# A change to a kernel

A Trainium2 kernel in raw Bass. Each change is traced through the code before it is run; then its result is given, and at the end why.

## The inputs

From the reference program:

~~~python
D_MODEL = 1024
BATCH = 1
SEQ = 256
DEPTH = 2
N_MIXERS = 2
N_GLA_LAYERS = (DEPTH + 1) // 2
N_SB_LAYERS = DEPTH // 2
D_FF = 2816
EPS = 1e-6
GLA_HEADS = 4
GLA_DK = D_MODEL // 2
GLA_DV = D_MODEL
GLA_HK = GLA_DK // GLA_HEADS
GLA_HV = GLA_DV // GLA_HEADS
GLA_GATE_RANK = 16
GLA_GATE_TAU = 16.0
GLA_CHUNK = 64
GLA_IN_COLS = GLA_DK + GLA_DK + GLA_DV + GLA_DV + GLA_GATE_RANK
SB_HEADS = 16
SB_HD = D_MODEL // SB_HEADS
SB_QBLOCK = 128
SB_IN_COLS = 3 * D_MODEL
DEPTH_2 = 1
D_MIX = D_MODEL
D_CONV = D_MIX // 2
D_ATTN = D_MIX - D_CONV
CONV_WIDTH = 3
CONV_GROUPS = 8
HEAD_DIM = 64
V_DIM = 2 * HEAD_DIM
N_HEADS = D_ATTN // V_DIM
Q_WIDTH = N_HEADS * 2 * HEAD_DIM
D_IN = 3 * D_CONV + 2 * Q_WIDTH + N_HEADS * V_DIM
Q_BLOCK = 128
N_EXPERT_GROUPS = 4
EXPERTS_PER_GROUP = 8
TOP_K = 2
D_EXPERT = D_MODEL // 2
_drawn_inputs = setup_inputs
def setup_inputs(seed=0):
    out = dict(first_inputs(seed))
    for name, value in second_inputs(seed + 1).items():
        if name != "x":
            out[name + "_2"] = value
    return out
def setup_inputs(seed=0):
    import zlib
    import numpy as np
    out = dict(_drawn_inputs(seed))
    spreads = {}
    factors = {'conv_out_g_2': 12.511,
     'q_norm_g_2': 4.094,
     'k_norm_g_2': 4.936,
     'lambda_k2_2': 3.907,
     'attn_subln_g_2': 13.408,
     'lambda_q1_2': 2.948,
     'ffn_norm_g_2': 5.352}
    for name, (base, spread) in spreads.items():
        noise = np.random.default_rng([zlib.crc32(name.encode()), seed]).standard_normal(out[name].shape)
        drawn = base * np.exp(spread * noise) if base else spread * noise
        out[name] = __import__('jax').numpy.asarray(drawn.astype(out[name].dtype))
    for name, factor in factors.items():
        out[name] = (out[name] * factor).astype(out[name].dtype)
    return out
~~~

## The kernel

This version passes the check below. Parts that the changes do not touch are left out, as marked.

~~~python
from contextlib import ExitStack
import numpy as np
import concourse.bass as bass
from concourse import mybir
F32 = mybir.dt.float32
F32R = mybir.dt.float32r
I32 = mybir.dt.int32
U32 = mybir.dt.uint32
ALU = mybir.AluOpType
ACT = mybir.ActivationFunctionType
AX = mybir.AxisListType.X
P = 128
TOKENS = 256
TT = TOKENS // P
D = 1024
KD = D // P
EPS = 1e-6
BANK = 512
SLOT = 2048
RING = 3
D_FF = 2816
CHUNK = 256
# ... lines 23 to 28 left out
GLA_HEADS, GLA_K, GLA_V, GLA_RANK = 4, 128, 256, 16
# ... lines 30 to 32 left out
SB_HEADS, SB_HD = 16, 64
GROUP = 4
SB_GROUPS = SB_HEADS // GROUP
DA_HEADS, DA_HD, DA_V = 4, 64, 128
# ... lines 37 to 40 left out
GROUPS, PER_GROUP, EXPERTS = 4, 8, 32
D_EXP = 512
SLOTS = 64
# ... lines 44 to 50 stand in the diff
                  ("ffn2", FFN_PIECES), ("sb_in", IN_PIECES), ("sb_out", OUT_PIECES), ("ffn3", FFN_PIECES),
                  ("mix_in", IN_PIECES), ("mix_out", OUT_PIECES), ("experts", 0)]:
    FIRST_PIECE[_name] = _at
    _at += _n
STOP = None
def build(nc, t, out):
    ctx = ExitStack()
    with ctx:
        def sb(name, shape, dt=F32):
            return ctx.enter_context(nc.sbuf_tensor(name, shape, dt))
        def sem(name):
            return ctx.enter_context(nc.semaphore(name))
        raw = sb("raw", [P, RING, SLOT])
        high = sb("high", [P, RING, SLOT], F32R)
        low = sb("low", [P, RING, SLOT], F32R)
        hT_high = sb("hT_high", [P, KD, TOKENS], F32R)
        hT_low = sb("hT_low", [P, KD, TOKENS], F32R)
        aT_high = sb("aT_high", [P, 2, TOKENS], F32R)
        aT_low = sb("aT_low", [P, 2, TOKENS], F32R)
        zero_r = sb("zero_r", [P, BANK], F32R)
        x = sb("x", [P, TT, D])
        h = sb("h", [P, TT, D])
        gate = sb("gate", [P, TT, CHUNK])
        act_tok = sb("act_tok", [P, TT, CHUNK])
# ... lines 75 to 79 left out
        ident = sb("ident", [P, P])
# ... lines 81 to 94 left out
        SCRATCH = 10752
        scratch = sb("scratch", [P, SCRATCH])
# ... lines 97 to 99 left out
            def take(self, n):
                self.at += n
                assert self.at <= SCRATCH, self.at
                return scratch[:, self.at - n:self.at]
        psum = ctx.enter_context(nc.psum_tensor("psum", [P, 8, BANK], F32))
        def banks(a, n=1):
            return psum[:, a:a + n, :].rearrange("p b n -> p (b n)")
        Y = [banks(0, 2), banks(2, 2)]
        GU = [banks(4), banks(5)]
# ... lines 109 to 117 stand in the diff
        x_loaded, gain_loaded = sem("x_loaded"), [sem("gain_loaded0"), sem("gain_loaded1")]
        small_loaded, mix_loaded = sem("small_loaded"), sem("mix_loaded")
        small_high, small_low = sem("small_high"), sem("small_low")
        x_ready, squares, h_ready = sem("x_ready"), sem("squares"), sem("h_ready")
        roots, eps_set = sem("roots"), sem("eps_set")
        turned, turn_high, turn_low = sem("turned"), sem("turn_high"), sem("turn_low")
        gu_first, gate_ready, act_ready = sem("gu_first"), sem("gate_ready"), sem("act_ready")
        a_turned, a_high, a_low = sem("a_turned"), sem("a_high"), sem("a_low")
        in_first, in_copied = sem("in_first"), [sem("in_copied0"), sem("in_copied1")]
        g = {n: sem("gla_" + n) for n in ("rank", "rank_sb", "rankT", "rankT_sb", "z", "abs", "ln", "qkT", "q_sb",
                                          "k_sb", "diff", "decay", "scaled", "scores", "kept", "out", "sq", "silu", "summed", "roots")}
        s = {n: sem("sb_" + n) for n in ("qkT", "q_sb", "k_sb", "z", "z_sb", "ln", "sp", "sums", "arg", "exp", "w",
                                         "out", "out_sb", "even")}
# ... lines 131 to 141 stand in the diff
        ffns = [(t[f"ffn{1 + i % 2}_w_gate"][i // 2], t[f"ffn{1 + i % 2}_w_up"][i // 2],
                 t[f"ffn{1 + i % 2}_w_down"][i // 2]) for i in range(4)]
# ... lines 144 to 146 left out
        GLA_TURN, SB_TURN, MIX_TURN = 2, 6, 9
# ... lines 148 to 182 stand in the diff
            return buf[:, p % RING, :].rearrange("p (k n) -> p k n", k=4)
        def two_k(buf, p):
            return buf[:, p % RING, :].rearrange("p (k n) -> p k n", k=2)
# ... lines 186 to 205 left out
        def norm_dve(dve, step, k, scale, last_piece):
            for tt in range(TT):
                if k == 0:
                    dve.wait_ge(x_loaded, 16)
                elif k != 7:
                    dve.wait_ge(used, last_piece + 1)
                    dve.scalar_tensor_tensor(x[:, tt, :], Y[tt], scale, x[:, tt, :], ALU.mult,
                                             ALU.add).then_inc(x_ready, 1)
# ... lines 214 to 222 left out
        X_COUNT = {1: 0, 2: 2, 3: 4, 4: 6, 5: 8, 6: 10, 8: 14}
# ... lines 224 to 239 left out
        def turn_pe(pe, n, who):
            if n == 0:
                pe.wait_ge(consts, 1)
            for tt in range(TT):
                pe.wait_ge(h_ready, 2 * H_ORDER.index(who) + (TT if who in ("sb", "mix") else tt + 1))
                for k in range(KD):
                    dst = psum[:, 4 + k // 2, (k % 2) * TOKENS + tt * P:(k % 2) * TOKENS + (tt + 1) * P]
# ... lines 247 to 260 left out
        def clear_Y(pe):
            for b in range(4):
                pe.matmul(banks(b), zero_r[:, 0:P], zero_r[:, :], start=True, stop=True, skip_group_check=True)
# ... lines 264 to 283 left out
        def down_pe(pe, p, r, count_a):
            pe.wait_ge(a_low, count_a)
            pe.wait_ge(split, p + 1 + scales_with(r, 3))
            for k in range(2):
                for tt in range(TT):
                    for n in range(2):
                        tok, cols = slice(tt * P, (tt + 1) * P), slice(n * BANK, (n + 1) * BANK)
# ... lines 291 to 313 left out
        def flat(buf):
            return buf[:, :, :].rearrange("p k n -> p (k n)")
        def ffn_act(act, i):
            b, done = FIRST_PIECE[f"ffn{i}"], N_CHUNKS * i
            def chunk(p, r, number, gu_used):
# ... lines 319 to 327 left out
        def ffn_dve(dve, i):
            b, done = FIRST_PIECE[f"ffn{i}"], N_CHUNKS * i
            def chunk(p, r, number):
# ... lines 331 to 694 left out
                dve.tensor_tensor(late_part(v), late_part(v), mask, ALU.mult).then_inc(s["sp"], 1)
# ... lines 696 to 738 left out
        def mix_pe(pe):
# ... lines 740 to 745 left out
            def dots(hd):
                if hd >= 2:
                    pe.wait_ge(m["dots_sb"], hd - 1)
                for c in range(2):
                    rows, at, dst = slice(DA_HD * c, DA_HD * (c + 1)), hd * TOKENS, banks(2 * (hd % 2) + c)
                    pe.matmul(dst[:, 0:P], mqT[rows, at:at + P], mkT[rows, at:at + P], start=True, stop=True,
                              skip_group_check=True)
# ... lines 753 to 808 left out
        def mix_dve(dve, step):
# ... lines 810 to 835 left out
            def scores(hd):
                v = mdot[hd % 2].rearrange("p (c n) -> p c n", c=2)
                src = psum[:, 2 * (hd % 2):2 * (hd % 2) + 2, 0:3 * P]
# ... lines 839 to 884 left out
        def mix_pool(pool, step):
            pool.wait_ge(x_ready, X_COUNT[5] + 2)
# ... lines 887 to 890 left out
            for dst, src in loads:
                pool.dma_start(dst, src.partition_broadcast(P)).then_inc(mix_loaded, 16)
# ... lines 893 to 913 left out
        def take(n, dt=F32):
            taken[0] += n
            assert taken[0] <= TT * GLA_COLS
# ... lines 917 to 923 stand in the diff
        group_exp, group_gate = take(TT * GROUPS), take(TT)
        group_hot, group_pick, mine = take(TT * GROUPS), take(TT * EXPERTS), take(TT * PER_GROUP)
        top, top_at, pick = take(TT * 8), take(TT * 8, U32), take(TT * 2)
        gap, gap_exp, share = take(TT), take(TT), take(2 * TT)
        takes, takes_any = take(2 * TT * EXPERTS), take(TT * EXPERTS)
        counts = take(3 * EXPERTS)
        count, rank = counts[:, 0:EXPERTS], counts[:, EXPERTS:]
        over, over_to, over_from, tile_base = take(EXPERTS), take(EXPERTS), take(EXPERTS), take(EXPERTS)
# ... lines 932 to 958 stand in the diff
            step(dve.tensor_copy(logits, ROUTE[:, 0:CNT]))
            lg = by_tile(logits)
            step(dve.tensor_copy(by_tile(group_pad)[:, :, 0:GROUPS], lg[:, :, 0:GROUPS]))
# ... lines 962 to 967 left out
            dve.tensor_tensor(by_tile(group_exp), lg[:, :, 0:GROUPS], highest.to_broadcast([P, TT, GROUPS]),
                              ALU.subtract).then_inc(e["gexp_in"], 1)
# ... lines 970 to 988 left out
            dve.tensor_tensor(gap, by_tile(top)[:, :, 1], by_tile(top)[:, :, 0], ALU.subtract).then_inc(e["gexp_in"], 1)
# ... lines 990 to 999 left out
            dve.tensor_tensor(takes_any, takes[:, 0:half], takes[:, half:], ALU.add).then_inc(e["picked"], 1)
            dve.wait_ge(e["gexp"], 2)
# ... lines 1002 to 1007 left out
            dve.wait_ge(e["ranks"], 1)
# ... lines 1009 to 1023 left out
            for table, of in ((item, item_of), (place_in, place_of)):
                step(dve.tensor_tensor(chosen.rearrange("p (k n) -> p k n", k=2), takes.rearrange("p (k n) -> p k n", k=2),
# ... lines 1026 to 1037 stand in the diff
            def along(v):
                return v.rearrange("p (o n) -> p o n", o=1).to_broadcast([P, n, EXPERTS])
# ... lines 1040 to 1043 left out
            step(dve.tensor_tensor(grid(over_expert), grid(over_expert), along(iota[:, 0:EXPERTS]), ALU.mult))
            dve.tensor_reduce(plan_f[:, 1 + EXPERTS:], grid(over_expert), AX, ALU.add)
# ... lines 1046 to 1054 stand in the diff
            n = GROUPS + EXPERTS
            for tt in range(TT):
# ... lines 1057 to 1060 left out
            ins.then_inc(e["logits"], 1)
            pe.wait_ge(e["picked"], 1)
            a = [takes_any[:, tt * EXPERTS:(tt + 1) * EXPERTS] for tt in range(TT)]
            for c, terms in enumerate((((ones[:, 0:P], a[0]), (ones[:, 0:P], a[1])), ((strict[:, :], a[0]),),
                                       ((ones[:, 0:P], a[0]), (strict[:, :], a[1])))):
                for i, (lhs, rhs) in enumerate(terms):
# ... lines 1067 to 1078 stand in the diff
        def expert_gate_up_loads(sp, p, r, expert):
            for j in range(4):
                piece_loads(sp, p + j, r, gate_up_parts(p + j, experts[0][expert], experts[1][expert], j % 2, (j // 2) * CHUNK))
        def expert_down_loads(sp, p, r, expert):
            for j in range(2):
# ... lines 1084 to 1133 stand in the diff
            def gate_up(j, p, r):
                q = p + j
                pe.wait_ge(split, q + 1 + scales_with(r, 3))
                for k in range(4):
                    kk = 4 * (j % 2) + k
                    ins = both_parts(GU[j // 2], XT[:, kk, :], four_k(high, q)[:, k, :], four_k(low, q)[:, k, :],
                                     start=kk == 0, stop=kk == KD - 1)
                ins.then_inc(used, 1)
            def turn_inner(i):
# ... lines 1143 to 1154 stand in the diff
                    for k in range(2):
# ... lines 1156 to 1189 stand in the diff
            def rows_high(i):
                act.wait_ge(e["x_turned"], i + 1)
                act.activation(XT[:, :, 0:SLOTS], slots_x, ACT.Copy).then_inc(e["x_high"], 1)
            def rest(chunk, used_value):
                act.wait_ge(used, used_value)
                act.activation(gu_rest[chunk][0:SLOTS, :], GU[chunk][SLOTS:P, :], ACT.Copy).then_inc(e["gu_rest"], 1)
            def silu(chunk, count):
                act.wait_ge(e["gu_sum"], count)
# ... lines 1198 to 1206 stand in the diff
            silu(0, 1)
            round_piece(act, BODY + 1)
# ... lines 1209 to 1219 stand in the diff
                round_piece(act, BODY + 5, r)
                rest(1, i * 6 + (BODY + 4))
# ... lines 1222 to 1225 left out
                result(i * 6 + (BODY + 6))
            inner_high(n)
# ... lines 1228 to 1234 stand in the diff
                                  ALU.subtract).then_inc(e["a_low"], 1)
            def rows_low(i):
# ... lines 1237 to 1278 stand in the diff
                inner(1, i * 2 + 4)
                split_piece(dve, BODY + 7, r)
# ... lines 1281 to 1295 stand in the diff
            sp.dma_start(x[:, :, :], t["x"][0].rearrange("(a p) n -> p a n", p=P)).then_inc(x_loaded, 16)
            ffn_loads(sp, 0)
# ... lines 1298 to 1315 left out
            if STOP == "mix":
                b = FIRST_PIECE["experts"]
                for half in range(2):
# ... lines 1319 to 1327 stand in the diff
            def step(ins):
                n_steps[0] += 1
                ins.then_inc(pool_step, 1)
                pool.wait_ge(pool_step, n_steps[0])
            def select(v, op, fill, base, pattern, by_partition):
                step(nc.gpsimd.affine_select(out=v, in_=v, compare_op=op, fill=fill, base=base, pattern=pattern,
                                             channel_multiplier=by_partition))
# ... lines 1335 to 1342 left out
            for dst, src in ((router[:, :, 0:GROUPS], t["w_router_group_2"]), (router[:, :, GROUPS:], t["w_router_expert_2"])):
                pool.dma_start(dst, src[0].rearrange("(k p) n -> p k n", p=P)).then_inc(small_loaded, 16)
# ... lines 1345 to 1349 left out
            pool.memset(strict[:, :], 1.0)
            pool.memset(levels[:, :, :], 0.0)
# ... lines 1352 to 1360 stand in the diff
                select(causal[:, c * P:(c + 1) * P], ALU.is_ge, NEG, 0, [[-1, P]], 1)
# ... lines 1362 to 1368 left out
            for k in range(2, 9):
                if k - 2 != 6:
                    pool.wait_ge(h_ready, 2 * H_ORDER.index(f"n{k - 2}") + 2)
                else:
                    pool.wait_ge(x_ready, 14)
# ... lines 1374 to 1376 left out
                if k == 7:
# ... lines 1378 to 1388 stand in the diff
            def step(ins):
                n_steps[0] += 1
                ins.then_inc(act_step, 1)
                act.wait_ge(act_step, n_steps[0])
# ... lines 1393 to 1401 left out
            act.activation(flat(gkw_high), flat(gkw), ACT.Copy).then_inc(small_high, 1)
            turn_act(act, 1)
            act.wait_ge(g["rank"], 1)
            act.activation(grank, TURN_A[:, 0:TT * GLA_RANK], ACT.Copy).then_inc(g["rank_sb"], 1)
# ... lines 1406 to 1430 left out
            def step(ins):
                n_steps[0] += 1
                ins.then_inc(dve_step, 1)
                dve.wait_ge(dve_step, n_steps[0])
# ... lines 1435 to 1506 left out
~~~

## The check

Each version is built for the chip and then run in the instruction-level simulator with its race detector on. The run must end, and the outputs must be finite and agree with the reference within bounds. A version can fail by a data race, a semaphore race, a deadlock, NaN or inf, wrong values, a read of memory that it has not written, or a refusal by the build. The simulator fills memory that was never written with NaN and refuses most reads of bytes that still belong to an earlier tile. The race detector takes semaphore waits and drains, with what follows from them, as order. Queue order serves between TensorE's matmuls and transposes, except in the row-tile case below; on another engine it does not order a compute instruction's write after an earlier compute instruction's read, whatever the distance. It also counts as data races, when nothing orders them, two engines on one PSUM bank and 32-partition quadrant, reads included; two matmuls from different row tiles of one tiling mode into one bank and quadrant; and two Pool instructions in which different Q7 cores both read or both write the same 16 partitions, the cores being counted from each operand's start partition. A wait on an engine's compute instruction covers its earlier compute instructions. Most reads of SBUF or PSUM bytes last written under another tensor's name are refused, padding included.

## Change 1, to the kernel above

~~~diff
--- before.py
+++ after.py
@@ -44,7 +44,7 @@
 MAX_OVER = 2 * TOKENS // (SLOTS + 1)
 MAX_TILES = TOKENS // SLOTS
 ITEMS = EXPERTS + MAX_OVER
-ITEM_COLS = ITEMS + 2
+ITEM_COLS = ITEMS + 1
 FIRST_PIECE = {}
 _at = 0
 for _name, _n in [("ffn0", FFN_PIECES), ("gla_in", IN_PIECES), ("gla_out", OUT_PIECES), ("ffn1", FFN_PIECES),
@@ -109,9 +109,7 @@
         TURN_A = banks(6)
         TURN_X = banks(7)
         conv_rows = nc.dram_tensor("conv_rows", (TOKENS + CONV_W - 1, D_CONV), F32, kind="Internal").ap()
-        h_rows = nc.dram_tensor("h_rows", (TOKENS, D), F32, kind="Internal").ap()
-        y_rows = nc.dram_tensor("y_rows", (ITEMS * SLOTS, D), F32, kind="Internal").ap()
-        landed = [sem(f"landed{i}") for i in range(RING)]
+        landed = [sem(f"landed{i}") for i in range(2 * RING)]
         rounded, split, used = sem("rounded"), sem("split"), sem("used")
         consts = sem("consts")
         pool_step, dve_step, act_step = sem("pool_step"), sem("dve_step"), sem("act_step")
@@ -131,11 +129,11 @@
         m = {n: sem("mix_" + n) for n in ("u", "zeros", "stored", "shifted", "qk", "qkT", "q_sb", "k_sb", "dots",
                                           "bias", "exp", "a", "aT", "aT_sb", "out", "sq", "lam", "lam_exp",
                                           "qk_sq", "qk_sum", "qk_root", "dots_sb", "conv", "sum", "root")}
-        e = {n: sem("moe_" + n) for n in ("h_stored", "logits", "gexp_in", "gexp", "picked", "ranks", "maps", "index",
-                                          "plan", "x_index", "x_landed", "x_turned", "x_high",
-                                          "x_low", "gu_rest", "gu_sum", "silu", "act", "a_turned", "a_high", "a_low",
-                                          "y_rest", "y_sb", "y_stored", "picks", "iota",
-                                          "pe_passed", "pool_passed")}
+        e = {n: sem("moe_" + n) for n in ("logits", "gexp_in", "gexp", "picked", "ranks", "slots", "slot_rows",
+                                          "slot_rows_sb", "plan", "tables", "pick_parts", "picks", "x_turned",
+                                          "x_high", "x_low", "gu_rest", "gu_sum", "shares", "share_sb", "silu", "act",
+                                          "a_turned", "a_high", "a_low", "y_high", "y_low", "spread_parts", "spreads",
+                                          "scattered", "pe_passed", "pool_passed")}
         final, stored_out = sem("final"), sem("stored_out")
         w_in = {"gla_in": t["gla_w_in"][0], "sb_in": t["sb_w_in"][0], "mix_in": t["w_in_2"][0]}
         w_out = {"gla_out": t["gla_w_out"][0], "sb_out": t["sb_w_out"][0], "mix_out": t["w_out_2"][0]}
@@ -148,35 +146,49 @@
         H_ORDER = ["n0", "n1", "gla", "n2", "n3", "n4", "sb", "n5", "n7", "mix", "n8"]
         def scales_with(r, n):
             return 0 if isinstance(r, int) and r == 0 else r * n
+        MOE = FIRST_PIECE["experts"]
+        more_raw = scratch[:, SCRATCH - RING * SLOT:]
+        def raw_of(p):
+            if p < MOE or p % (2 * RING) < RING:
+                return raw[:, p % RING, :]
+            return more_raw[:, (p % RING) * SLOT:(p % RING + 1) * SLOT]
+        def landed_of(p, r):
+            if p < MOE:
+                return landed[p % RING], 32 * (p // RING + 1) + scales_with(r, 32)
+            before = MOE // RING if p % (2 * RING) < RING else 0
+            return landed[p % (2 * RING)], 32 * (before + (p - MOE) // (2 * RING) + 1) + scales_with(r, 16)
         def piece_loads(sp, p, r, parts):
+            slots = RING if p < MOE + RING else 2 * RING
             if p >= RING or not isinstance(r, int):
-                sp.wait_ge(split, p - RING + 1 + scales_with(r, 3))
+                sp.wait_ge(split, p - slots + 1 + scales_with(r, 3))
+            if p == MOE + RING:
+                sp.wait_ge(h_ready, 2 * H_ORDER.index("mix") + TT)
             for dst, src in parts:
-                sp.dma_start(dst, src).then_inc(landed[p % RING], 16)
+                sp.dma_start(dst, src).then_inc(landed_of(p, r)[0], 16)
         def round_piece(act, p, r=0):
-            act.wait_ge(landed[p % RING], 32 * (p // RING + 1) + scales_with(r, 32))
+            act.wait_ge(*landed_of(p, r))
             if p >= RING or not isinstance(r, int):
                 act.wait_ge(used, p - RING + 1 + scales_with(r, 3))
-            act.activation(high[:, p % RING, :], raw[:, p % RING, :], ACT.Copy).then_inc(rounded, 1)
+            act.activation(high[:, p % RING, :], raw_of(p), ACT.Copy).then_inc(rounded, 1)
         def split_piece(dve, p, r=0):
             dve.wait_ge(rounded, p + 1 + scales_with(r, 3))
-            dve.tensor_tensor(low[:, p % RING, :], raw[:, p % RING, :], high[:, p % RING, :].bitcast(F32),
+            dve.tensor_tensor(low[:, p % RING, :], raw_of(p), high[:, p % RING, :].bitcast(F32),
                               ALU.subtract).then_inc(split, 1)
         def product(pe, psum_out, lhs_high, lhs_low, rhs_high, rhs_low, start, stop=False):
             pe.matmul(psum_out, lhs_high, rhs_high, start=start, stop=False, skip_group_check=True)
             pe.matmul(psum_out, lhs_high, rhs_low, start=False, stop=False, skip_group_check=True)
             return pe.matmul(psum_out, lhs_low, rhs_high, start=False, stop=stop, skip_group_check=True)
         def gate_up_parts(p, w_gate, w_up, half, col):
-            dst = raw[:, p % RING, :].rearrange("p (k n) -> p k n", k=4)
+            dst = raw_of(p).rearrange("p (k n) -> p k n", k=4)
             rows = slice(half * 4 * P, (half + 1) * 4 * P)
             return [(dst[:, :, i * CHUNK:(i + 1) * CHUNK],
                      w[rows, bass.ds(col, CHUNK)].rearrange("(k p) n -> p k n", p=P)) for i, w in enumerate((w_gate, w_up))]
         def down_parts(p, w_down, row):
-            dst = raw[:, p % RING, :].rearrange("p (k n) -> p k n", k=2)
+            dst = raw_of(p).rearrange("p (k n) -> p k n", k=2)
             src = w_down[bass.ds(row, 2 * P), :].rearrange("(k p) n -> p k n", p=P)
             return [(dst[:, i, :], src[:, i, :]) for i in range(2)]
         def in_parts(p, w, half, n):
-            dst = raw[:, p % RING, :].rearrange("p (k n) -> p k n", k=4)
+            dst = raw_of(p).rearrange("p (k n) -> p k n", k=4)
             src = w[half * 4 * P:(half + 1) * 4 * P, n * BANK:(n + 1) * BANK].rearrange("(k p) n -> p k n", p=P)
             return [(dst[:, 2 * i:2 * i + 2, :], src[:, 2 * i:2 * i + 2, :]) for i in range(2)]
         def four_k(buf, p):
@@ -917,7 +929,7 @@
             v = pa[:, taken[0] - n:taken[0]]
             return v if dt is F32 else v.bitcast(dt)
         iota = take(SLOTS)
-        token = take(TT)
+        own_slot = take(1)
         logits = take(TT * (GROUPS + EXPERTS))
         group_pad, group_top, group_at = take(TT * 8), take(TT * 8), take(TT * 8, U32)
         group, group_off = take(TT), take(TT)
@@ -932,27 +944,28 @@
         tile_no, place_in, item = take(TT * EXPERTS), take(TT * EXPERTS), take(TT * EXPERTS)
         chosen = take(2 * TT * EXPERTS)
         item_of, place_of, slot_of = take(2 * TT), take(2 * TT), take(2 * TT)
-        slot_index = take(2 * TT, I32)
-        hot_place, hot_item = take(2 * TT * SLOTS), take(2 * TT * ITEM_COLS)
-        index, x_index = take(ITEM_COLS, I32), take(1, I32)
+        from_slot = take(2 * TT)
+        share_slot = take(1)
+        pick_by_k, picks = take(2 * TT * SLOTS), take(TT * SLOTS)
+        slot_rows = take(2 * TOKENS)
+        spread_part = take(2 * TOKENS)
         over_expert, over_test = take(MAX_OVER * EXPERTS), take(MAX_OVER * EXPERTS)
         plan_f, plan = take(1 + ITEMS), take(1 + ITEMS, I32)
-        x_rows, y_sb = scratch[:, 0:D], scratch[:, D:2 * D]
-        picked_rows = [scratch[:, (2 + q) * D:(3 + q) * D] for q in range(2 * TT)]
+        y_high, y_low = flat(hT_low)[:, 0:D], flat(hT_low)[:, D:2 * D]
+        spread = flat(aT_low)[:, 0:TOKENS]
         ROUTE = banks(6)
-        CNT, IDX = TT * (GROUPS + EXPERTS), 256
+        CNT = TT * (GROUPS + EXPERTS)
+        SLOT_ROWS = banks(7)
         experts = [t[f"w_exp_{n}_2"].rearrange("o g e k n -> (o g e) k n") for n in ("gate", "up", "down")]
         XT = hT_high[:, :, 0:P]
         AT = flat(aT_high).rearrange("p (f n) -> p f n", f=4)
-        gu_rest, gu_sum = [picked_rows[0][:, c * BANK:(c + 1) * BANK] for c in range(2)], [
-            picked_rows[1][:, c * BANK:(c + 1) * BANK] for c in range(2)]
-        y_rest = picked_rows[2]
-        MOE = FIRST_PIECE["experts"]
+        gu_rest, gu_sum = [[scratch[:, i * D + c * BANK:i * D + (c + 1) * BANK] for c in range(2)] for i in range(2)]
+        ITEM_Y = banks(6, 2)
         BODY = MOE + 4
         def k_of(v, k):
             return v[:, k * TT:(k + 1) * TT]
         def route_dve(dve, step):
-            dve.wait_ge(e["iota"], 1)
+            dve.wait_ge(e["tables"], 1)
             dve.memset(group_pad, -3e38)
             dve.memset(plan_f, 0.0)
             dve.wait_ge(e["logits"], 1)
@@ -1026,12 +1039,7 @@
                                        table.rearrange("p (o n) -> p o n", o=1).to_broadcast([P, 2, half]), ALU.mult))
                 step(dve.tensor_reduce(of, chosen.rearrange("p (q n) -> p q n", n=EXPERTS), AX, ALU.add))
             step(dve.scalar_tensor_tensor(slot_of, item_of, float(SLOTS), place_of, ALU.mult, ALU.add))
-            dve.tensor_copy(slot_index, slot_of)
-            for q in range(2 * TT):
-                dve.tensor_scalar(hot_place[:, q * SLOTS:(q + 1) * SLOTS], iota, place_of[:, q:q + 1], None, ALU.is_equal)
-                ins = dve.tensor_scalar(hot_item[:, q * ITEM_COLS:(q + 1) * ITEM_COLS], iota[:, 0:ITEM_COLS],
-                                        item_of[:, q:q + 1], token[:, q % TT:q % TT + 1], ALU.is_equal, ALU.mult)
-            ins.then_inc(e["maps"], 1)
+            dve.tensor_scalar(from_slot, slot_of, float(SLOTS), None, ALU.add).then_inc(e["slots"], 1)
             n = MAX_OVER
             def grid(v):
                 return v.rearrange("p (j n) -> p j n", j=n)
@@ -1046,9 +1054,6 @@
             dve.tensor_copy(plan_f[:, 1:1 + EXPERTS], iota[:, 0:EXPERTS])
             step(dve.tensor_scalar(plan_f[:, 0:1], over_to[:, EXPERTS - 1:EXPERTS], EXPERTS - 1.0, None, ALU.add))
             dve.tensor_copy(plan, plan_f).then_inc(e["plan"], 1)
-            dve.wait_ge(e["index"], 1)
-            step(dve.tensor_copy(index[0:SLOTS, :], ROUTE[0:SLOTS, IDX:IDX + ITEM_COLS]))
-            dve.tensor_copy(x_index[0:SLOTS, :], index[0:SLOTS, 0:1]).then_inc(e["x_index"], 1)
         def route_pe(pe):
             turn_pe(pe, TURN_OF_NORM[8], "n8")
             pe.wait_ge(turn_low, 4 * (TURN_OF_NORM[8] + 1))
@@ -1067,12 +1072,11 @@
                     ins = pe.matmul(ROUTE[:, CNT + c * EXPERTS:CNT + (c + 1) * EXPERTS], lhs, rhs, start=c == 0 and i == 0,
                                     stop=i == len(terms) - 1, skip_group_check=True)
             ins.then_inc(e["ranks"], 1)
-            pe.wait_ge(e["maps"], 1)
+            pe.wait_ge(e["slots"], 1)
             for q in range(2 * TT):
-                ins = pe.matmul(ROUTE[0:SLOTS, IDX:IDX + ITEM_COLS], hot_place[:, q * SLOTS:(q + 1) * SLOTS],
-                                hot_item[:, q * ITEM_COLS:(q + 1) * ITEM_COLS], start=q == 0, stop=q == 2 * TT - 1,
-                                skip_group_check=True)
-            ins.then_inc(e["index"], 1)
+                ins = pe.matmul(SLOT_ROWS[:, q * P:(q + 1) * P], slot_of[:, q:q + 1].to_broadcast([P, P]), ident[:, :],
+                                start=True, stop=True, skip_group_check=True)
+            ins.then_inc(e["slot_rows"], 1)
         def rounds(eng):
             eng.wait_ge(e["plan"], 1)
             return eng.value_load(plan[0:1, 0:1], min_val=EXPERTS - 1, max_val=ITEMS - 1)
@@ -1084,50 +1088,74 @@
                 piece_loads(sp, p + j, r, down_parts(p + j, experts[2][expert], j * 2 * P))
         def moe_sp(sp):
             expert_gate_up_loads(sp, MOE, 0, 0)
+            expert_gate_up_loads(sp, BODY, 0, 1)
+            expert_down_loads(sp, BODY + 4, 0, 0)
             n = rounds(sp)
             def expert_of(i):
                 return sp.value_load(plan[0:1, bass.ds(i + 1, 1)], min_val=0, max_val=EXPERTS - 1)
-            with sp.Fori(0, n) as i:
+            with sp.Fori(1, n) as i:
                 expert_gate_up_loads(sp, BODY, i * 2, expert_of(i + 1))
                 expert_down_loads(sp, BODY + 4, i * 2, expert_of(i))
             expert_down_loads(sp, BODY, n * 2, expert_of(n))
-        def moe_pool(pool):
-            pool.wait_ge(h_ready, 2 * H_ORDER.index("n8") + TT)
-            pool.dma_start(h_rows.rearrange("(a p) n -> p a n", p=P), h[:, :, :]).then_inc(e["h_stored"], 16)
-            pool.wait_ge(e["h_stored"], 16)
+        def moe_pool(pool, step):
+            pool.wait_ge(x_ready, X_COUNT[8] + 2)
+            pool.iota(iota, pattern=[[1, SLOTS]], base=0, channel_multiplier=0, allow_small_or_imprecise_dtypes=True)
+            step(pool.iota(own_slot, pattern=[[0, 1]], base=-SLOTS, channel_multiplier=1,
+                           allow_small_or_imprecise_dtypes=True))
+            step(pool.tensor_scalar(own_slot[SLOTS:, :], own_slot[SLOTS:, :], -float(SLOTS), None, ALU.add))
+            pool.sem_inc(e["tables"], 1)
+            pool.wait_ge(e["logits"], 1)
+            pool.memset(y_high.bitcast(F32), 0.0)
+            pool.memset(y_low.bitcast(F32), 0.0).then_inc(e["y_low"], 1)
+            pool.memset(spread.bitcast(F32), 0.0).then_inc(e["spreads"], 1)
+            def pick(i):
+                if not isinstance(i, int) or i:
+                    pool.wait_ge(e["shares"], i)
+                pool.sem_inc(e["pool_passed"], 1)
+                pool.tensor_scalar(from_slot, from_slot, -float(SLOTS), None, ALU.add).then_inc(e["pick_parts"], 1)
+                pool.wait_ge(e["pick_parts"], i * 2 + 1)
+                pool.sem_inc(e["pool_passed"], 1)
+                for q in range(2 * TT):
+                    ins = pool.tensor_scalar(pick_by_k[:, q * SLOTS:(q + 1) * SLOTS], iota, from_slot[:, q:q + 1], None,
+                                             ALU.is_equal)
+                ins.then_inc(e["pick_parts"], 1)
+                pool.wait_ge(e["pick_parts"], i * 2 + 2)
+                pool.tensor_tensor(picks, pick_by_k[:, 0:TT * SLOTS], pick_by_k[:, TT * SLOTS:], ALU.add).then_inc(e["picks"], 1)
+            def spread_of(i):
+                pool.tensor_scalar(own_slot, own_slot, float(SLOTS), None, ALU.add).then_inc(e["spread_parts"], 1)
+                pool.wait_ge(e["spread_parts"], i * 3 + 1)
+                pool.sem_inc(e["pool_passed"], 1)
+                for k in range(2):
+                    pool.tensor_scalar(spread_part[:, k * TOKENS:(k + 1) * TOKENS], slot_rows[:, k * TOKENS:(k + 1) * TOKENS],
+                                       own_slot, None, ALU.is_equal).then_inc(e["spread_parts"], 1)
+                pool.wait_ge(e["scattered"], i + 1)
+                pool.wait_ge(e["spread_parts"], i * 3 + 3)
+                pool.tensor_tensor(spread, spread_part[:, 0:TOKENS], spread_part[:, TOKENS:],
+                                          ALU.add).then_inc(e["spreads"], 1)
+            pool.wait_ge(e["slots"], 1)
+            pick(0)
+            pick(1)
+            pool.wait_ge(e["slot_rows_sb"], 1)
             n = rounds(pool)
-            def gather(i):
-                pool.wait_ge(e["x_index"], i + 1)
-                if not isinstance(i, int) or i:
-                    pool.wait_ge(e["x_turned"], i)
-                pool.sem_inc(e["pool_passed"], 1)
-                pool.indirect_dma_start(out=x_rows[0:SLOTS, :], out_offset=None, in_=h_rows,
-                                        in_offset=bass.IndirectOffsetOnAxis(ap=x_index[0:SLOTS, 0:1], axis=0)
-                                        ).then_inc(e["x_landed"], 16)
-            def store(i):
-                pool.wait_ge(e["y_sb"], i + 1)
-                pool.dma_start(y_rows[bass.ds(i * SLOTS, SLOTS), :], y_sb[0:SLOTS, :]).then_inc(e["y_stored"], 16)
-            for i in range(3):
-                gather(i)
             with pool.Fori(0, n) as i:
-                gather(i + 3)
-                store(i)
-            store(n)
-            pool.wait_ge(e["y_stored"], n * 16 + 32)
-            pool.sem_inc(e["pool_passed"], 1)
-            for q in range(2 * TT):
-                pool.indirect_dma_start(out=picked_rows[q], out_offset=None, in_=y_rows,
-                                        in_offset=bass.IndirectOffsetOnAxis(ap=slot_index[:, q:q + 1], axis=0)
-                                        ).then_inc(e["picks"], 16)
+                pick(i + 2)
+                spread_of(i)
+            spread_of(n)
         def moe_pe(pe):
             route_pe(pe)
             def turn_rows(i):
-                pe.wait_ge(e["x_landed"], (i + 1) * 16)
-                pe.sem_inc(e["pe_passed"], 1)
+                pe.wait_ge(e["picks"], i + 1)
                 for k in range(KD):
-                    ins = pe.transpose(TURN_X[:, k * SLOTS:(k + 1) * SLOTS], x_rows[0:SLOTS, k * P:(k + 1) * P],
-                                       ident[0:SLOTS, 0:SLOTS])
+                    for tt in range(TT):
+                        ins = pe.matmul(GU[0][:, k * SLOTS:(k + 1) * SLOTS], h[:, tt, k * P:(k + 1) * P],
+                                        picks[:, tt * SLOTS:(tt + 1) * SLOTS], start=tt == 0, stop=tt == TT - 1,
+                                        skip_group_check=True)
                 ins.then_inc(e["x_turned"], 1)
+            def shares():
+                for q in range(2 * TT):
+                    ins = pe.matmul(GU[1][0:SLOTS, 4 * SLOTS:4 * SLOTS + 1], pick_by_k[:, q * SLOTS:(q + 1) * SLOTS],
+                                    share[:, q:q + 1], start=q == 0, stop=q == 2 * TT - 1, skip_group_check=True)
+                ins.then_inc(e["shares"], 1)
             def both_parts(out, lhs, rhs_high, rhs_low, start, stop):
                 pe.matmul(out, lhs, rhs_high, start=start, stop=False, skip_group_check=True)
                 return pe.matmul(out, lhs, rhs_low, start=False, stop=stop, skip_group_check=True)
@@ -1143,12 +1171,10 @@
                 pe.wait_ge(e["act"], i * 2 + 2)
                 pe.sem_inc(e["pe_passed"], 1)
                 for f in range(4):
-                    ins = pe.transpose(TURN_A[:, f * SLOTS:(f + 1) * SLOTS], act_tok[0:SLOTS, f // 2, (f % 2) * P:(f % 2 + 1) * P],
+                    ins = pe.transpose(GU[1][:, f * SLOTS:(f + 1) * SLOTS], act_tok[0:SLOTS, f // 2, (f % 2) * P:(f % 2 + 1) * P],
                                        ident[0:SLOTS, 0:SLOTS])
                 ins.then_inc(e["a_turned"], 1)
-            def down(p, r, i):
-                pe.wait_ge(e["a_low"], i + 1)
-                pe.wait_ge(e["y_stored"], i * 16 + 16)
+            def down(p, r):
                 for j in range(2):
                     q = p + j
                     pe.wait_ge(split, q + 1 + scales_with(r, 3))
@@ -1156,34 +1182,59 @@
                         f = 2 * j + k
                         for c in range(2):
                             cols = slice(c * BANK, (c + 1) * BANK)
-                            ins = both_parts(Y[0][:, cols], AT[:, f, :], two_k(high, q)[:, k, cols],
+                            ins = both_parts(ITEM_Y[:, cols], AT[:, f, :], two_k(high, q)[:, k, cols],
                                              two_k(low, q)[:, k, cols], start=f == 0, stop=f == 3)
                     ins.then_inc(used, 1)
+            def scatter(i):
+                pe.wait_ge(e["y_low"], i + 1)
+                pe.wait_ge(e["spreads"], i + 1)
+                for part in (y_high, y_low):
+                    for tt in range(TT):
+                        for c in range(2):
+                            cols = slice(c * BANK, (c + 1) * BANK)
+                            ins = pe.matmul(Y[tt][:, cols], spread[:, tt * P:(tt + 1) * P], part[:, cols], start=False,
+                                            stop=False, skip_group_check=True)
+                ins.then_inc(e["scattered"], 1)
+            pe.wait_ge(x_ready, X_COUNT[8] + 2)
+            clear_Y(pe)
+            turn_rows(0)
+            shares()
+            pe.wait_ge(e["x_low"], 1)
+            for j in range(2):
+                gate_up(j, MOE, 0)
+            pe.wait_ge(e["share_sb"], 1)
+            for j in range(2, 4):
+                gate_up(j, MOE, 0)
             n = rounds(pe)
-            turn_rows(0)
-            pe.wait_ge(e["x_low"], 1)
-            for j in range(4):
-                gate_up(j, MOE, 0)
+            pe.wait_ge(e["gu_sum"], 1)
             turn_rows(1)
             with pe.Fori(0, n) as i:
                 pe.wait_ge(e["x_low"], i + 2)
-                pe.wait_ge(e["gu_sum"], i * 2 + 2)
                 gate_up(0, BODY, i * 2)
+                pe.wait_ge(e["act"], i * 2 + 2)
+                shares()
                 turn_inner(i)
-                for j in range(1, 4):
+                gate_up(1, BODY, i * 2)
+                scatter(i)
+                pe.wait_ge(e["a_low"], i + 1)
+                pe.wait_ge(e["share_sb"], i + 2)
+                for j in range(2, 4):
                     gate_up(j, BODY, i * 2)
+                pe.wait_ge(e["gu_sum"], i * 2 + 3)
                 turn_rows(i + 2)
-                down(BODY + 4, i * 2, i)
+                down(BODY + 4, i * 2)
             turn_inner(n)
-            down(BODY, n * 2, n)
-        slots_x = TURN_X.rearrange("p (k n) -> p k n", n=SLOTS)
-        slots_a = TURN_A[:, 0:4 * SLOTS].rearrange("p (k n) -> p k n", n=SLOTS)
+            scatter(n)
+            pe.wait_ge(e["a_low"], n + 1)
+            down(BODY, n * 2)
+            scatter(n + 1)
+        slots_x = GU[0].rearrange("p (k n) -> p k n", n=SLOTS)
+        slots_a = GU[1][:, 0:4 * SLOTS].rearrange("p (k n) -> p k n", n=SLOTS)
         def moe_act(act):
             act.wait_ge(e["gexp_in"], 1)
             act.activation(group_exp, group_exp, ACT.Exp).then_inc(e["gexp"], 1)
             act.wait_ge(e["gexp_in"], 2)
             act.activation(gap_exp, gap, ACT.Exp).then_inc(e["gexp"], 1)
-            n = rounds(act)
             def inner_high(i):
                 act.wait_ge(e["a_turned"], i + 1)
                 act.activation(AT[:, :, 0:SLOTS], slots_a, ACT.Copy).then_inc(e["a_high"], 1)
@@ -1198,9 +1249,11 @@
                 act.activation(gate[0:SLOTS, chunk, :], gu_sum[chunk][0:SLOTS, 0:CHUNK], ACT.Silu).then_inc(e["silu"], 1)
             def result(used_value):
                 act.wait_ge(used, used_value)
-                act.activation(y_rest[0:SLOTS, :], Y[0][SLOTS:P, :], ACT.Copy).then_inc(e["y_rest"], 1)
+                act.activation(y_high, ITEM_Y, ACT.Copy).then_inc(e["y_high"], 1)
+            round_piece(act, MOE + 2)
+            act.wait_ge(e["slot_rows"], 1)
+            act.activation(slot_rows, SLOT_ROWS, ACT.Copy).then_inc(e["slot_rows_sb"], 1)
             rows_high(0)
-            round_piece(act, MOE + 2)
             round_piece(act, MOE + 3)
             rest(0, MOE + 2)
             round_piece(act, BODY)
@@ -1209,11 +1262,12 @@
             rest(1, MOE + 4)
             rows_high(1)
             silu(1, 2)
+            n = rounds(act)
             with act.Fori(0, n) as i:
                 r = i * 2
                 round_piece(act, BODY + 2, r)
+                inner_high(i)
                 round_piece(act, BODY + 3, r)
-                inner_high(i)
                 rest(0, i * 6 + (BODY + 2))
                 round_piece(act, BODY + 4, r)
                 silu(0, i * 2 + 3)
@@ -1228,7 +1282,6 @@
             result(n * 6 + (BODY + 2))
         def moe_dve(dve, step):
             route_dve(dve, step)
-            n = rounds(dve)
             def inner_low(i):
                 dve.wait_ge(e["a_high"], i + 1)
                 dve.tensor_tensor(AT[:, :, SLOTS:P], slots_a, AT[:, :, 0:SLOTS].bitcast(F32),
@@ -1237,42 +1290,44 @@
                 dve.wait_ge(e["x_high"], i + 1)
                 dve.tensor_tensor(XT[:, :, SLOTS:P], slots_x, XT[:, :, 0:SLOTS].bitcast(F32),
                                   ALU.subtract).then_inc(e["x_low"], 1)
-            def next_index(i):
-                dve.wait_ge(e["x_landed"], i * 16)
-                dve.tensor_copy(x_index[0:SLOTS, :], index[0:SLOTS, bass.ds(i, 1)]).then_inc(e["x_index"], 1)
+            def share_out(count):
+                dve.wait_ge(e["shares"], count)
+                dve.tensor_copy(share_slot[0:SLOTS, :], GU[1][0:SLOTS, 4 * SLOTS:4 * SLOTS + 1]).then_inc(e["share_sb"], 1)
             def add_rest(chunk, count):
                 dve.wait_ge(e["gu_rest"], count)
                 dve.tensor_tensor(gu_sum[chunk][0:SLOTS, :], GU[chunk][0:SLOTS, :], gu_rest[chunk][0:SLOTS, :],
                                   ALU.add).then_inc(e["gu_sum"], 1)
             def inner(chunk, count):
                 dve.wait_ge(e["silu"], count)
-                dve.tensor_tensor(act_tok[0:SLOTS, chunk, :], gate[0:SLOTS, chunk, :], gu_sum[chunk][0:SLOTS, CHUNK:2 * CHUNK],
-                                  ALU.mult).then_inc(e["act"], 1)
+                if isinstance(count, int) and count == 1:
+                    dve.wait_ge(e["share_sb"], 1)
+                dve.scalar_tensor_tensor(act_tok[0:SLOTS, chunk, :], gate[0:SLOTS, chunk, :], share_slot[0:SLOTS, :],
+                                         gu_sum[chunk][0:SLOTS, CHUNK:2 * CHUNK], ALU.mult, ALU.mult).then_inc(e["act"], 1)
             def result(i):
-                dve.wait_ge(e["y_rest"], i + 1)
-                dve.tensor_tensor(y_sb[0:SLOTS, :], Y[0][0:SLOTS, :], y_rest[0:SLOTS, :], ALU.add).then_inc(e["y_sb"], 1)
-            next_index(1)
+                dve.wait_ge(e["y_high"], i + 1)
+                dve.tensor_tensor(y_low, ITEM_Y, y_high.bitcast(F32), ALU.subtract).then_inc(e["y_low"], 1)
+            split_piece(dve, MOE + 2)
             rows_low(0)
-            split_piece(dve, MOE + 2)
+            share_out(1)
             split_piece(dve, MOE + 3)
             add_rest(0, 1)
             split_piece(dve, BODY)
             inner(0, 1)
-            next_index(2)
             split_piece(dve, BODY + 1)
             add_rest(1, 2)
             rows_low(1)
             inner(1, 2)
+            n = rounds(dve)
             with dve.Fori(0, n) as i:
                 r = i * 2
                 split_piece(dve, BODY + 2, r)
+                inner_low(i)
+                share_out(i + 2)
                 split_piece(dve, BODY + 3, r)
-                inner_low(i)
                 add_rest(0, i * 2 + 3)
                 split_piece(dve, BODY + 4, r)
                 inner(0, i * 2 + 3)
                 split_piece(dve, BODY + 5, r)
-                next_index(i + 3)
                 add_rest(1, i * 2 + 4)
                 rows_low(i + 2)
                 split_piece(dve, BODY + 6, r)
@@ -1281,15 +1336,9 @@
                 result(i)
             inner_low(n)
             result(n)
-            dve.wait_ge(e["picks"], 2 * TT * 16)
-            for k in range(2):
-                for tt in range(TT):
-                    q = k * TT + tt
-                    ins = dve.scalar_tensor_tensor(x[:, tt, :], picked_rows[q], share[:, q:q + 1], x[:, tt, :], ALU.mult,
-                                                   ALU.add)
-                if k == 0:
-                    step(ins)
-            ins.then_inc(final, 1)
+            dve.wait_ge(e["scattered"], n + 2)
+            for tt in range(TT):
+                dve.tensor_tensor(x[:, tt, :], Y[tt], x[:, tt, :], ALU.add).then_inc(final, 1)
         block = ctx.enter_context(nc.Block())
         @block.sync
         def _(sp):
@@ -1319,9 +1368,10 @@
                     piece_loads(sp, b + half, 0, gate_up_parts(b + half, ffns[1][0], ffns[1][1], half, 0))
                 return
             moe_sp(sp)
-            sp.wait_ge(final, 1)
-            sp.dma_start(out[0].rearrange("(a p) n -> p a n", p=P), x[:, :, :]).then_inc(stored_out, 16)
-            sp.wait_ge(stored_out, 16)
+            for tt in range(TT):
+                sp.wait_ge(final, tt + 1)
+                sp.dma_start(out[0, tt * P:(tt + 1) * P, :], x[:, tt, :]).then_inc(stored_out, 16)
+            sp.wait_ge(stored_out, TT * 16)
         @block.gpsimd
         def _(pool):
             n_steps = [0]
@@ -1352,9 +1402,6 @@
             step(pool.memset(causal[:, :], 0.0))
             select(ident[:, :], ALU.not_equal, 1.0, 0, [[-1, P]], 1)
             pool.dma_start(conv_rows[0:CONV_W - 1, :], zero_r[0:CONV_W - 1, :].bitcast(F32)).then_inc(m["zeros"], 16)
-            rows = y_rows[EXPERTS * SLOTS:, :].rearrange("r n -> (r n)").rearrange("(j p n) -> p j n", p=P, n=BANK)
-            pool.dma_start(rows, zero_r[:, :].bitcast(F32).rearrange("p (j n) -> p j n", j=1).to_broadcast(
-                [P, MAX_OVER, BANK])).then_inc(e["y_stored"], 16)
             select(suffix[:, :], ALU.is_ge, 0.0, 0, [[-1, P]], 1)
             select(strict[:, :], ALU.is_gt, 0.0, 0, [[1, P]], -1)
             for c in (0, 2):
@@ -1378,11 +1425,7 @@
                     mix_pool(pool, step)
             mix_conv_pool(pool, step)
             if STOP == "mix": return
-            pool.wait_ge(x_ready, X_COUNT[8] + 2)
-            pool.iota(iota, pattern=[[1, SLOTS]], base=0, channel_multiplier=0, allow_small_or_imprecise_dtypes=True)
-            pool.iota(token, pattern=[[P, TT]], base=0, channel_multiplier=1,
-                      allow_small_or_imprecise_dtypes=True).then_inc(e["iota"], 1)
-            moe_pool(pool)
+            moe_pool(pool, step)
         @block.scalar
         def _(act):
             n_steps = [0]
~~~

### Trace

1. The diff, in order.
   - `ITEM_COLS` shrinks. `h_rows` and `y_rows` go. `landed` grows from 3 to 6 semaphores, and the set `e` is renamed from 28 to 31 names.
   - `raw_of` and `landed_of` add three raw slots in `scratch[:, 4608:10752]`. The piece helpers follow.
   - `pa` loses `token`, `slot_index`, the hot tables, `index` and `x_index`, and gains `own_slot`, `from_slot`, `share_slot`, `pick_by_k`, `picks`, `slot_rows` and `spread_part`.
   - `y_high`/`y_low` lie in `hT_low`, and `spread` in `aT_low`. `SLOT_ROWS` is bank 7, `ITEM_Y` banks 6-7. Turned x moves to bank 4, turned act and shares to bank 5.
   - Routing ends in `slots` and `slot_rows`. SP issues its first trip outside the loop.
   - Pool builds one-hot matrices instead of gathering. PE gains `shares` and `scatter`. ACT and DVE are reordered. The tail adds `Y` to x and stores each half.

2. Does the slot arithmetic fit? An FFN has 2816/256 = 11 chunks of three pieces, 33. A 3072-column input projection has 12 pieces, an output projection 4. `MOE` = 4·33 + 3·16 = 180, divisible by 6. Pieces 180-182 use raw slots 0-2 and 183-185 the new ones. Piece 180 waits `landed[0]` at 32·61; 183 waits `landed[3]` at 32; 186 waits `landed[0]` at 32·62. A trip adds 16·2i = 32i, one piece per slot. Each count matches.

3. Is a raw slot refilled early? Piece 186 waits split >= 181, the split of piece 180; its `landed` wait came before that. Pieces 180-182 keep distance 3. `high` and `low` still have three slots and `round_piece` keeps `used >= p-2`. Piece 183 waits h_ready 20, the mix output. The last readers of that scratch region are in omitted lines. In the MoE part `gu_rest` and `gu_sum` end at column 2048, below 4608.

4. SP prefetch: `BODY` with expert 1 and `BODY+4` with expert 0 match plan entries 1 and 0, which come from iota. `Fori(1, n)` continues, and the tail loads expert(n)'s down at r=2n. Piece 188 needs split 183, which requires nothing from SP beyond pieces already issued.

5. Pool tables: `own_slot` is p-64, then p-128 for p>=64. That second operation starts at partition 64, so its cores differ from the iota's. `step` waits before and after it, which meets the Trainium skill's warning (GPSIMD Engine Reference) that consecutive Pool instructions are no barrier. `spread_of(0)` makes it p mod 64, matching the high/low row pairs in `AT`.

6. `pick`: `from_slot` starts at slot+64, so pick(i) compares slot-64i with 0..63. `pick_parts` counts two per pick: pick(0) waits 1 and 2, pick(1) 3 and 4, pick(i+2) 2i+5 and 2i+6. PE reads `pick_by_k` and `picks` for item i before incrementing `shares` to i+1; pick(i+1) waits for exactly that.

7. Can Pool overwrite `spread_part` while the previous `tensor_tensor` still reads it? The `scattered` wait comes only after the writes. However, spread_of(i+1) first waits `spread_parts >= 3i+4`, an increment of a Pool instruction issued later than that `tensor_tensor`. A wait on an engine's compute instruction covers its earlier compute instructions, so this is ordered. `own_slot` and `pick_by_k` are covered by the same kind of wait.

8. `slot_rows`: a column broadcast as lhsT against `ident` gives slot_of[n] on every partition; four 128-column blocks fill bank 7. ACT copies it before `rows_high(0)`, so x_low 1 puts that copy before PE's first `down` into banks 6-7.

9. Bank 4: turn_rows(0) follows turn_low. gate_up(0) follows x_low, hence both readers. turn_rows(1) waits gu_sum 1, after ACT's `rest(0)` and DVE's `add_rest(0)`. In trip i, turn_rows(i+2) waits gu_sum 2i+3, the same event.

10. Bank 5: trip i waits act 2i+2, then `shares()`, then `turn_inner(i)` with no `share_sb` wait. Can DVE's read of column 256 meet those transposes in one bank and quadrant? DVE issues `inner_low(i)` before `share_out(i+2)`; it waits a_high i+1, which ACT gives after a_turned i+1, the last transpose. The read is later. The transposes cover columns 0-255, so column 256 survives. PE writes bank 5 again only after a_low i+1 and share_sb i+2. In the prologue, gate_up(2) waits share_sb 1.

11. `share_slot`: the overwrite waits shares i+2, which follows act 2i+2, the last read. The reads in `inner(0, 2i+3)` wait silu, which follows gu_sum from a DVE instruction after `share_out`. That chain supplies the fence the Trainium skill demands (VectorE: DVE Perf Modes, on a same-engine read after write).

12. Output: scatter(0) waits y_low 1 and spreads 1, Pool's zero memsets, issued after `logits`, so `hT_low` and `aT_low` are no longer read. scatter(i) needs y_low i+1 and spreads i+1. down(0) leads to y_high 1 and y_low 2; spread_of(0) gives spreads 2; scatter(1) pairs item 0 with its slots. Tail: scatter(n) takes n+1 and scatter(n+1) takes n+2. `scattered` ends at n+2, as DVE expects. `y_low` has two incrementers, but DVE's first follows scatter(0), so wait 1 cannot be met by the wrong one. ITEM_Y is rewritten only after the y_low wait.

13. Accumulation: `clear_Y` waits x_ready 16 and starts banks 0-3 with zeros, setting their bits; scatters use start=False. No other start reaches those banks, so they accumulate as the Trainium skill (PSUM page) states. Sharing the weight inside `act_tok` is linear in the down product, so values agree.

14. Deadlock, trip 0: PE gate_up(0) needs split BODY+1, done in the prologue. gate_up(1) needs BODY+2, before `inner_low`. gate_up(2) needs BODY+3, split after share_out(2). turn_rows(2) needs picks 3, from shares 2. ACT `inner_high(0)` needs only turn_inner(0). The extra item n+1 picks nothing and yields zeros. No cycle appears.

15. Legality and space: Pool touches no PSUM. The matmuls pair F32 with F32 and F32R with F32R. `pa` grows by about 950 columns to roughly 3000, well below two tiles of GLA columns. Semaphores stay under the 256 on the core, of which some are reserved.

16. Forecast: no fault found. The riskiest new access is `share_out` in bank 5 beside `turn_inner`, closed by `dve.wait_ge(e["a_high"], i + 1)`. The remaining risk is the unseen mix and norm use of scratch above column 4608.

Verdict before the run: it passes the check (chance of passing: 80 in 100).

### Result

The version passed the check.

## Why change 1 passed

A near version was refused by the build:

~~~text
ValueError: I-793: Engine Pool is invalid for TensorScalarPtr instruction. Must be DVE. A scalar_tensor_tensor runs only on the Vector engine (DVE), and the compiler refuses the program. Use nc.vector.scalar_tensor_tensor
  line 1354, in build: @block.gpsimd
  line 1407, in _: moe_pool(pool, step)
  line 1122, in moe_pool: spread_of(i)
  line 1113, in spread_of: pool.scalar_tensor_tensor(spread, slot_rows[:, TOKENS:], own, spread_part, ALU.is_equal,
~~~

From that version to this one (the hunks that bear on the fault; 10 others are left out):

~~~diff
--- before.py
+++ after.py
@@ -932,12 +945,13 @@
         chosen = take(2 * TT * EXPERTS)
         item_of, place_of, slot_of = take(2 * TT), take(2 * TT), take(2 * TT)
-        from_slot = take(2 * TT * ITEM_COLS)
+        from_slot = take(2 * TT)
         share_slot = take(1)
         pick_by_k, picks = take(2 * TT * SLOTS), take(TT * SLOTS)
         slot_rows = take(2 * TOKENS)
-        spread_part, spread = take(TOKENS), take(TOKENS, F32R)
+        spread_part = take(2 * TOKENS)
         over_expert, over_test = take(MAX_OVER * EXPERTS), take(MAX_OVER * EXPERTS)
         plan_f, plan = take(1 + ITEMS), take(1 + ITEMS, I32)
-        y_high, y_low = scratch[:, 0:D].bitcast(F32R), scratch[:, D:2 * D].bitcast(F32R)
+        y_high, y_low = flat(hT_low)[:, 0:D], flat(hT_low)[:, D:2 * D]
+        spread = flat(aT_low)[:, 0:TOKENS]
         ROUTE = banks(6)
         CNT = TT * (GROUPS + EXPERTS)
@@ -1100,16 +1112,24 @@
                 if not isinstance(i, int) or i:
                     pool.wait_ge(e["shares"], i)
+                pool.sem_inc(e["pool_passed"], 1)
+                pool.tensor_scalar(from_slot, from_slot, -float(SLOTS), None, ALU.add).then_inc(e["pick_parts"], 1)
+                pool.wait_ge(e["pick_parts"], i * 2 + 1)
+                pool.sem_inc(e["pool_passed"], 1)
                 for q in range(2 * TT):
-                    ins = pool.tensor_scalar(pick_by_k[:, q * SLOTS:(q + 1) * SLOTS], iota,
-                                             from_slot[:, bass.ds(i + q * ITEM_COLS, 1)], None, ALU.is_equal)
+                    ins = pool.tensor_scalar(pick_by_k[:, q * SLOTS:(q + 1) * SLOTS], iota, from_slot[:, q:q + 1], None,
+                                             ALU.is_equal)
                 ins.then_inc(e["pick_parts"], 1)
-                pool.wait_ge(e["pick_parts"], i + 1)
+                pool.wait_ge(e["pick_parts"], i * 2 + 2)
                 pool.tensor_tensor(picks, pick_by_k[:, 0:TT * SLOTS], pick_by_k[:, TT * SLOTS:], ALU.add).then_inc(e["picks"], 1)
             def spread_of(i):
-                own = own_slot[:, bass.ds(i, 1)]
-                pool.tensor_scalar(spread_part, slot_rows[:, 0:TOKENS], own, None, ALU.is_equal).then_inc(e["spread_parts"], 1)
+                pool.tensor_scalar(own_slot, own_slot, float(SLOTS), None, ALU.add).then_inc(e["spread_parts"], 1)
+                pool.wait_ge(e["spread_parts"], i * 3 + 1)
+                pool.sem_inc(e["pool_passed"], 1)
+                for k in range(2):
+                    pool.tensor_scalar(spread_part[:, k * TOKENS:(k + 1) * TOKENS], slot_rows[:, k * TOKENS:(k + 1) * TOKENS],
+                                       own_slot, None, ALU.is_equal).then_inc(e["spread_parts"], 1)
                 pool.wait_ge(e["scattered"], i + 1)
-                pool.wait_ge(e["spread_parts"], i + 1)
-                pool.scalar_tensor_tensor(spread, slot_rows[:, TOKENS:], own, spread_part, ALU.is_equal,
+                pool.wait_ge(e["spread_parts"], i * 3 + 3)
+                pool.tensor_tensor(spread, spread_part[:, 0:TOKENS], spread_part[:, TOKENS:],
                                           ALU.add).then_inc(e["spreads"], 1)
             pool.wait_ge(e["slots"], 1)
~~~

The place where the near version broke was the Pool's two-term one-hot in `spread_of`. Both terms must be formed and added with instructions that Pool accepts. This version writes two `pool.tensor_scalar(..., own_slot, None, ALU.is_equal)` results into the two halves of `spread_part`, then issues `pool.tensor_tensor(spread, spread_part[:, 0:TOKENS], spread_part[:, TOKENS:], ALU.add)`.

The near version fused the second comparison with the addition in `pool.scalar_tensor_tensor(spread, slot_rows[:, TOKENS:], own, spread_part, ALU.is_equal, ...)`. The build named that call: a `scalar_tensor_tensor` runs only on the Vector engine. The deciding rule comes from the message.

The split needs twice the buffer, hence `spread_part = take(2 * TOKENS)`, and a recount. Each call raises `spread_parts` by three: one for the `own_slot` update and two for the comparisons. So `pool.wait_ge(e["spread_parts"], i * 3 + 3)` orders both comparisons before the sum. The next call's wait for `3i + 4` orders the sum's reads before `spread_part` is rewritten. `pool.wait_ge(e["scattered"], i + 1)` keeps the new `spread` behind the PE's reads of the old one.

On the DVE, `scalar_tensor_tensor` in `inner` and in forming `slot_of` remains legal.

The trace in hindsight. The forecast was right. Steps 7 and 12 closed the order of the Pool's spread work. Step 15 checked legality only as far as "Pool touches no PSUM" and the matmul dtypes; it never asked which operations Pool accepts, the near version's fault.
Step 14 is false in "gate_up(2) needs BODY+3, split after share_out(2)": count `BODY + 3` comes from `split_piece(dve, BODY + 2, r)`, which stands before `inner_low(i)` and `share_out(i + 2)`. Only `gate_up(3)`, at `BODY + 4`, needs the split after `share_out`.
Step 3 left scratch above column 4608 to omitted lines; the pass settles that order for the simulator, not for a chip. Step 15 asserted that `pa` fits although `GLA_COLS` is not printed; the build, which runs `assert taken[0] <= TT * GLA_COLS`, confirms that it fits.

To carry over. When elementwise work is placed on Pool, check each instruction kind against that engine as well as its operands. When a fused operation is split in two, recount the semaphore increments per trip and the size of the intermediate buffer.
